# A change to a kernel

A Trainium2 kernel in raw Bass. Each change is traced through the code before it is run; then its result is given, and at the end why.

## The inputs

From the reference program:

~~~python
D_MODEL = 1024
BATCH = 1
SEQ = 256
DEPTH = 2
HEAD_DIM = 64
MOBA_HEADS = 8
SWA_HEADS = 8
SWA_KV_HEADS = 2
MOBA_WIDTH = MOBA_HEADS * HEAD_DIM
SWA_WIDTH = SWA_HEADS * HEAD_DIM
SWA_KV_WIDTH = SWA_KV_HEADS * HEAD_DIM
MIX_WIDTH = MOBA_WIDTH + SWA_WIDTH
IN_WIDTH = 3 * MOBA_WIDTH + SWA_WIDTH + 2 * SWA_KV_WIDTH
MOBA_BLOCK = 256
MOBA_TOPK = 3
MOBA_Q_CHUNK = 32
SWA_WINDOW = 128
D_FF = -(-8 * D_MODEL // (3 * 256)) * 256
ROPE_THETA = 10000.0
EPS = 1e-6
NEG_INF = -1e30
SPLIT_OFFSETS = [MOBA_WIDTH, 2 * MOBA_WIDTH, 3 * MOBA_WIDTH,
                 3 * MOBA_WIDTH + SWA_WIDTH, 3 * MOBA_WIDTH + SWA_WIDTH + SWA_KV_WIDTH]
kernel_name = "hymba_moba_swa_sink_sandwich_trunk"
_drawn_inputs = setup_inputs
def setup_inputs(seed: int = 0) -> dict:
    key = jax.random.key(seed)
    ks = jax.random.split(key, 16)
    f32 = jnp.float32
    def nrm(k, shape, scale):
        return jax.random.normal(k, shape, f32) * scale
    def gain(k, width):
        return 1.0 + 0.05 * jax.random.normal(k, (DEPTH, width), f32)
    return {
        "x": jax.random.normal(ks[0], (BATCH, SEQ, D_MODEL), f32),
        "w_in": nrm(ks[1], (DEPTH, D_MODEL, IN_WIDTH), D_MODEL ** -0.5),
        "b_in": nrm(ks[2], (DEPTH, IN_WIDTH), 0.02),
        "w_out": nrm(ks[3], (DEPTH, MIX_WIDTH, D_MODEL), MIX_WIDTH ** -0.5),
        "g_attn_pre": gain(ks[4], D_MODEL),
        "g_attn_post": gain(ks[5], D_MODEL),
        "g_moba_out": gain(ks[6], MOBA_WIDTH),
        "g_swa_out": gain(ks[7], SWA_WIDTH),
        "attn_sinks": nrm(ks[8], (DEPTH, SWA_HEADS), 0.5),
        "g_ffn_pre": gain(ks[9], D_MODEL),
        "g_ffn_post": gain(ks[10], D_MODEL),
        "w_gate": nrm(ks[11], (DEPTH, D_MODEL, D_FF), D_MODEL ** -0.5),
        "w_up": nrm(ks[12], (DEPTH, D_MODEL, D_FF), D_MODEL ** -0.5),
        "w_down": nrm(ks[13], (DEPTH, D_FF, D_MODEL), D_FF ** -0.5),
    }
def setup_inputs(seed=0):
    import zlib
    import numpy as np
    out = dict(_drawn_inputs(seed))
    spreads = {}
    factors = {'attn_sinks': 3.348}
    for name, (base, spread) in spreads.items():
        noise = np.random.default_rng([zlib.crc32(name.encode()), seed]).standard_normal(out[name].shape)
        drawn = base * np.exp(spread * noise) if base else spread * noise
        out[name] = __import__('jax').numpy.asarray(drawn.astype(out[name].dtype))
    for name, factor in factors.items():
        out[name] = (out[name] * factor).astype(out[name].dtype)
    return out
~~~

## The kernel

This version passes the check below. Parts that the changes do not touch are left out, as marked.

~~~python
from contextlib import ExitStack
import concourse.bass as bass
from concourse import mybir
F32 = mybir.dt.float32
F32R = mybir.dt.float32r
BF16 = mybir.dt.bfloat16
ACT = mybir.ActivationFunctionType
ALU = mybir.AluOpType
AX = mybir.AxisListType
P = 128
D = 1024
T = 2
SEQ = P * T
HEAD = 64
HEADS = 8
GROUP = HEADS * HEAD
KV = 2 * HEAD
IN = 4 * GROUP + 2 * KV
FF = 2816
BANK = 512
SCALE = HEAD ** -0.5
EPS = 1e-6
NEG = -1e30
MOBA, SWA = 0, 1
BLOCK = 2048
BLOCKS = [("in", 0, 8, 3 * GROUP + GROUP, 256)]
for col in (3 * GROUP, GROUP, 0, 2 * GROUP):
    BLOCKS += [("in", k, 4, col, BANK) for k in (0, 4)]
FIRST_OUT = len(BLOCKS)
BLOCKS += [("out", k, 4, col, BANK) for k in (4, 0) for col in (0, BANK)]
FIRST_FFN = len(BLOCKS)
FFN_CHUNKS = -(-FF // BANK)
for c in range(FF // BANK):
    BLOCKS += [(m, k, 4, c * BANK, BANK) for m in ("gate", "up") for k in (0, 4)]
LAST = FFN_CHUNKS - 1
LAST_COLS = FF - LAST * BANK
BLOCKS += [("both", k, 4, LAST * BANK, BANK) for k in (0, 4)]
FIRST_DOWN = len(BLOCKS)
KF = FF // P
KF_OWN = 20
BLOCKS += [("down", k, 2, 0, D) for k in range(0, KF, 2)]
NB = len(BLOCKS)
PROJ_COLS = [(4 * GROUP, 256), (3 * GROUP, BANK), (GROUP, BANK), (0, BANK), (2 * GROUP, BANK)]
EARLY = {0: ((0, 2), (2, 4), (4, 6), (6, 8)), 1: ((0, 2), (2, 4))}
RAW = 3
SLOTS = 4
SKIP_AT = 38
def slot(b, slots=SLOTS):
    return b % slots if b < SKIP_AT else (b - NB) % slots
def before(b, slots=SLOTS):
    c = b - 1
    while slot(c % NB, slots) != slot(b, slots):
        c -= 1
    return c
def freed_by(b):
    needs = [max(before(x) for x in range(c + 1)) for c in range(NB)]
    return [c for c in range(NB) if needs[c] == b]
def completes(b, t):
    m, k0, nk, col, n = BLOCKS[b]
    if m == "down":
        return [("down", t, c) for c in range(2)] if k0 + nk == KF else []
    if m == "out":
        return [("out", t, col // BANK)] if k0 == 0 else []
    if k0 + nk < D // P:
        return []
    return [("proj", (b + 1) // 2, t)] if m == "in" else [(m, col // BANK, t)]
ROUNDS = [(0, (0, 1, 2, 3)), (1, (0, 1)), (1, (2, 3))]
class Order:
    def __init__(self, names):
        self.names = list(names)
        self.at = {n: i for i, n in enumerate(self.names)}
        self.n = len(self.names)
        self.said = 0
    def tick(self, name):
        assert self.names[self.said % self.n] == name, (self.names[self.said % self.n], name)
        self.said += 1
    def before(self, L, name):
        return L * self.n + self.at[name]
    def done(self, L, name):
        return L * self.n + self.at[name] + 1
HOLDS = [[] for _ in range(8)]
# ... lines 82 to 104 left out
HOLDS[6] += [("ht", 0, 0, 0), ("qk", 0, 0), ("qk", 1, 0), ("qk", 0, 1), ("qk", 1, 1), ("qk", 2, 0), ("qk", 2, 1),
             ("qk", 3, 0), ("qk", 3, 1), ("mix", SWA, 0), ("mix", SWA, 1), ("mix", MOBA, 0), ("mix", MOBA, 1),
             ("ht", 1, 0, 0)]
HOLDS[7] += [("ht", 0, 1, 0), ("proj", 0, 1), ("pv", SWA, 0), ("pv", SWA, 1), ("pv", MOBA, 0), ("pv", MOBA, 1), ("ht", 1, 1, 0)]
BANK_OF = {name: b for b in range(8) for name in HOLDS[b]}
def trunk(nc, x_in, b_in, g_attn_pre, g_attn_post, g_moba, g_swa, sinks_in,
          g_ffn_pre, g_ffn_post, w_blocks, cos_in, sin_in, xT_first_in, xT_second_in, out):
    depth = b_in.shape[0]
    with ExitStack() as ctx:
        def sb(name, shape, dt=F32):
            return ctx.enter_context(nc.sbuf_tensor(name, shape, dt))
        def sem(name):
            return ctx.enter_context(nc.semaphore(name))
        x = sb("x", [P, T, D])
        actT = {s: sb("actT_" + s, [P, D // P, SEQ], F32R) for s in "hl"}
        fT = {s: sb("fT_" + s, [P, KF_OWN, SEQ], F32R) for s in "hl"}
        raw = sb("raw", [P, RAW, BLOCK])
        w = {s: sb("w_" + s, [P, SLOTS, BLOCK], F32R) for s in "hl"}
        bias = sb("bias", [P, 2, BANK])
        gain_ffn = bias[:].rearrange("p a n -> p (a n)")
        gain_a = sb("gain_a", [P, D])
        gain_b = sb("gain_b", [P, D])
        work = sb("work", [P, 11, BANK])
        stage = work[:, 0, :]
        roped = {(ci, t): work[:, 1 + (T * ci + t - T) % 3, :] for ci in range(1, 4) for t in range(T)}
        probs, probsT = ({(g, r): work[:, (at - 4 if (g, r) == (MOBA, 2) else at):][:, 0:2, :]
                          for g in (SWA, MOBA) for r in range(3)} for at in (4, 6))
        o = [work[:, 8 + t, :] for t in range(T)]
        roped.update({(0, t): o[t][:, 0:KV] for t in range(T)})
        rope_tmp = work[:, 10, :]
        y = [work[:, 0:2, :], work[:, 4:6, :]]
# ... lines 136 to 163 left out
        bank = [ctx.enter_context(nc.psum_tensor(f"bank{b}", [P, BANK], F32)) for b in range(8)]
# ... lines 165 to 178 left out
        raw_in = [sem(f"raw_in{r}") for r in range(RAW)]
# ... lines 180 to 182 left out
        hi_ready = sem("hi_ready")
        lo_ready = sem("lo_ready")
        block_used = sem("block_used")
# ... lines 186 to 201 left out
        rstd_o_ready = sem("rstd_o_ready")
        o_scaled = sem("o_scaled")
        eps_added = sem("eps_added")
        last_eps_ready = sem("last_eps_ready")
        last_sum_ready = sem("last_sum_ready")
        half_ready = sem("half_ready")
        squares_ready = [sem(f"squares_ready{t}") for t in range(T)]
        crossed_in = [sem(f"crossed_in{t}") for t in range(T)]
        f_hi_ready = sem("f_hi_ready")
        last_silu_ready = sem("last_silu_ready")
        f_lo_ready = sem("f_lo_ready")
        pool_step = sem("pool_step")
        dve_step = sem("dve_step")
        HELD = [Order(names) for names in HOLDS]
        RAW_IN = [Order([b for b in range(NB) if slot(b, RAW) == n]) for n in range(RAW)]
        USED = Order([b for b in range(NB) if not completes(b, T - 1)])
        tiles = [(ph, t) for ph in range(2) for t in range(T)]
        X_READY, ROWS, SQ_X, R_X, R_Y = (Order(tiles) for _ in range(5))
        SQ_Y = Order([(ph, t, c) for ph, t in tiles for c in range(2)])
        groups = [(SWA, 0), (SWA, 1), (MOBA, 0), (MOBA, 1)]
        O_READY, R_O, O_SCALED = (Order(groups) for _ in range(3))
        later = [(1, 1), (2, 0), (2, 1), (3, 0), (3, 1)]
        turns = [(0, 0), (1, 0), (0, 1)] + later
        def turned(L, key):
            return len(turns) * L + turns.index(key) + 1
        rounds = [(g, r) for g in (SWA, MOBA) for r in range(3)]
        MAX = Order([(g, r, j) for g, r in rounds for j in range(2)])
        PV = Order([(g, r, j) for g, r in rounds for j in range(2) if r == 1 or j == 0])
        SINK_ARG, SINK_EXP = Order([0, 1]), Order([0, 1])
        HIT = Order([("ht", 0, 0, 0), ("ht", 0, 0, 1), ("ht", 0, 1, 0), ("ht", 0, 1, 1), ("mix", SWA, 0),
                     ("mix", SWA, 1), ("mix", MOBA, 0), ("mix", MOBA, 1), ("ht", 1, 0, 0), ("ht", 1, 0, 1),
                     ("ht", 1, 1, 0), ("ht", 1, 1, 1)])
        F_PARTS = Order([(c, t) for c in range(FFN_CHUNKS) for t in range(T)])
        def transposed(name):
            if name[0] == "ht":
                return actT, 4 * name[3], 4, name[2]
            if name[0] == "mix":
                return actT, 4 * name[1], 4, name[2]
            if 4 * name[1] < KF_OWN:
                return fT, 4 * name[1], 4, name[2]
            return actT, 4 * name[1] - KF_OWN, KF - 4 * name[1], name[2]
        def f_blocks(c):
            return min(4, KF - 4 * c)
        def f_count(L, c):
            return L * FFN_CHUNKS + c + 1
        def f_view(c, t):
            return crossed[t][:, 0:f_blocks(c) * P].rearrange("p (i k b) -> p k i b", i=4, b=32)
        def f_part(s, c, t):
            dst, k, nk, _ = transposed(("ft", c, t))
            return dst[s][:, k:k + nk, tokens(t)].rearrange("p k (i b) -> p k i b", b=32)
        def early_cols(b, p):
            n = BLOCKS[b][4]
            return slice(EARLY[b][p][0] * n, EARLY[b][p][1] * n)
        def tokens(t):
            return slice(t * P, (t + 1) * P)
        def broadcast(row, width):
            return row.rearrange("(a n) -> a n", a=1).broadcast_to([P, width])
        block = ctx.enter_context(nc.Block())
        @block.sync
        def _(sp):
            def place_free(sem, count):
                sp.wait_ge(sem, count)
                sp.sem_inc(places_free, 1)
            def load_block(L, b, wait=True):
                r = slot(b, RAW)
                if wait:
                    place_free(lo_ready, L * NB + before(b, RAW) + 1)
                sp.dma_start(raw[:, r, :], w_blocks[L, b]).then_inc(raw_in[r], 16)
            def load_bias(L, ci):
                col, n = PROJ_COLS[ci]
                sp.dma_start(bias[:, ci % 2, 0:n], broadcast(b_in[L, col:col + n], n)).then_inc(bias_in[ci % 2], 16)
            def load_sinks(L):
                sp.dma_start(sinks[:].rearrange("p j i -> p (j i)"), broadcast(sinks_in[L], HEADS)
                             ).then_inc(sinks_loaded, 16)
            def projected(L, ci, t):
                name = ("proj", ci, t)
                place_free(drained[BANK_OF[name]], HELD[BANK_OF[name]].done(L, name) + 1)
            def load_part(b, p):
                cols = early_cols(b, p)
                sp.dma_start(raw[:, b, cols], w_blocks[0, b, :, cols]).then_inc(part_in.get((b, p), raw_in[b]), 16)
            sp.dma_start(xT_row[0], xT_first_in).then_inc(xT_in_done[0], 16)
            for p in range(4):
# ... lines 284 to 286 left out
            load_part(1, 1)
            load_block(0, 2, wait=False)
            load_bias(0, 0)
            sp.dma_start(cos[:], cos_in.rearrange("(t p) n -> p t n", p=P)).then_inc(tables_in, 16)
            sp.dma_start(sin[:], sin_in.rearrange("(t p) n -> p t n", p=P)).then_inc(tables_in, 16)
            sp.dma_start(x[:, 0, :], x_in[0, 0:P, :]).then_inc(x_in_done[0], 16)
            load_block(0, 3)
            sp.dma_start(x[:, 1, :], x_in[0, P:SEQ, :]).then_inc(x_in_done[1], 16)
            load_sinks(0)
            load_bias(0, 1)
# ... lines 297 to 328 left out
            sp.wait_ge(x_ready, X_READY.done(depth - 1, (1, 0)))
            sp.dma_start(out[0, tokens(0), :], x[:, 0, :]).then_inc(out_done, 16)
            for c in range(2):
                sp.wait_ge(half_ready, c + 1)
                cols = slice(c * BANK, (c + 1) * BANK)
                sp.dma_start(out[0, tokens(1), cols], x[:, 1, cols]).then_inc(out_done, 16)
            sp.wait_ge(out_done, 16 * 3)
        @block.gpsimd
        def _(pool):
# ... lines 338 to 353 left out
            nc.gpsimd.memset(eps, EPS).then_inc(const_ready, 1)
            pool.wait_ge(const_ready, 4)
            nc.gpsimd.affine_select(out=ident[:], in_=ident[:], compare_op=ALU.not_equal, fill=1.0, base=0,
                                    pattern=[[-1, P]], channel_multiplier=1).then_inc(const_ready, 1)
# ... lines 358 to 362 left out
            PER_LAYER = 12
            n_step = [0]
            def link(L, ins):
                n_step[0] += 1
                ins.then_inc(pool_step, 1)
                pool.wait_ge(pool_step, n_step[0])
            def rms_x(L, ph, t):
                pool.wait_ge(squares_x, SQ_X.done(L, (ph, t)))
                nc.gpsimd.tensor_tensor(ss_x[:, t:t + 1], ss_x[:, t:t + 1], eps, ALU.add).then_inc(eps_added, 1)
                pool.wait_ge(eps_added, R_X.done(L, (ph, t)))
                nc.gpsimd.tensor_tensor(rstd_x[:, t:t + 1], ss_x[:, t:t + 1], minus_half, ALU.pow
                                        ).then_inc(rstd_x_ready, 1)
                R_X.tick((ph, t))
            def rms_y(L, ph, t):
                pool.wait_ge(squares_y, SQ_Y.done(L, (ph, t, 0)))
                add = nc.gpsimd.tensor_tensor(ss_y[:, t, 0:1], ss_y[:, t, 0:1], eps, ALU.add)
                if (L, ph, t) == (depth - 1, 1, 1):
# ... lines 380 to 382 left out
                if (L, ph, t) == (depth - 1, 1, 1):
                    pool.wait_ge(last_sum_ready, 1)
                else:
                    pool.wait_ge(squares_y, SQ_Y.done(L, (ph, t, 1)))
                    link(L, nc.gpsimd.tensor_tensor(ss_y[:, t, 0:1], ss_y[:, t, 0:1], ss_y[:, t, 1:2], ALU.add))
                nc.gpsimd.tensor_tensor(rstd_y[:, t:t + 1], ss_y[:, t, 0:1], minus_half, ALU.pow
                                        ).then_inc(rstd_y_ready, 1)
                R_Y.tick((ph, t))
            def rms_o(L, g, t):
                b = BANK_OF["pv", g, t]
                pool.wait_ge(drained[b], HELD[b].done(L, ("pv", g, t)) + 1)
                link(L, nc.gpsimd.tensor_tensor(ss_o[:, t:t + 1], ss_o[:, t:t + 1], eps, ALU.add))
                nc.gpsimd.tensor_tensor(rstd_o[:, t:t + 1], ss_o[:, t:t + 1], minus_half, ALU.pow
                                        ).then_inc(rstd_o_ready, 1)
                R_O.tick((g, t))
            def exchange(L, c, t):
                pool.wait_ge(squares_ready[t], f_count(L, c))
                if L or c:
                    pool.wait_ge(f_lo_ready, F_PARTS.before(L, (c, t)) - 1)
                n = 32 * f_blocks(c)
                for i in range(4):
                    for j in range(4):
                        ins = nc.gpsimd.tensor_copy(crossed[t][32 * j:32 * j + 32, i * n:(i + 1) * n],
                                                    squares[t][32 * i:32 * i + 32, j * n:(j + 1) * n])
                ins.then_inc(crossed_in[t], 1)
            pool.wait_ge(const_ready, 8)
            rms_x(0, 0, 0)
            rms_x(0, 0, 1)
            for L in range(depth):
                rms_o(L, SWA, 0)
                rms_o(L, SWA, 1)
                rms_o(L, MOBA, 0)
                rms_o(L, MOBA, 1)
                rms_y(L, 0, 0)
                rms_x(L, 1, 0)
                rms_y(L, 0, 1)
                rms_x(L, 1, 1)
                for c in range(FFN_CHUNKS):
                    for t in range(T):
                        exchange(L, c, t)
                rms_y(L, 1, 0)
                if L < depth - 1:
                    rms_x(L + 1, 0, 0)
                rms_y(L, 1, 1)
                if L < depth - 1:
                    rms_x(L + 1, 0, 1)
                assert n_step[0] == (L + 1) * PER_LAYER - 2 * (L == depth - 1), n_step
        @block.scalar
        def _(act):
            def hi(L, b, wait=True):
                r = slot(b, RAW)
                act.wait_ge(raw_in[r], RAW_IN[r].done(L, b) * 16)
                last = before(b)
                if last < 0 and completes(last % NB, T - 1):
                    pass
                elif completes(last % NB, T - 1):
                    name = completes(last, T - 1)[-1]
                    act.wait_ge(full[BANK_OF[name]], HELD[BANK_OF[name]].done(L, name))
                elif wait:
                    act.wait_ge(block_used, USED.done(L, last % NB) + (USED.n if last >= 0 else 0))
                nc.scalar.activation(w["h"][:, slot(b), :], raw[:, r, :], ACT.Copy).then_inc(hi_ready, 1)
            def hi_early(b, p):
                cols = early_cols(b, p)
                act.wait_ge(part_in.get((b, p), raw_in[b]), 16)
                nc.scalar.activation(w["h"][:, b, cols], raw[:, b, cols], ACT.Copy
                                     ).then_inc(hi_part.get((b, p), hi_ready), 1)
            def hiT_early(t, k0, k1):
                if k0 == 0:
                    act.wait_ge(xT_in_done[t], 16)
                for k in range(k0, k1):
                    nc.scalar.activation(actT["h"][:, k, tokens(t)], xT[t][:, k, :], ACT.Copy, scale=gT[:, k:k + 1]
                                         ).then_inc(hiT_first[t], 1)
            def after(L, b):
                for c in freed_by(b):
                    hi(L, c)
            def hiT(L, name):
                b = BANK_OF[name]
                dst, k, nk, t = transposed(name)
                act.wait_ge(full[b], HELD[b].done(L, name))
                nc.scalar.activation(dst["h"][:, k:k + nk, tokens(t)],
                                     bank[b][:, 0:nk * P].rearrange("p (k n) -> p k n", k=nk), ACT.Copy
                                     ).then_inc(hiT_ready, 1)
                HIT.tick(name)
            def hi_f(L, c, t):
                act.wait_ge(crossed_in[t], f_count(L, c))
                nc.scalar.activation(f_part("h", c, t), f_view(c, t), ACT.Copy).then_inc(f_hi_ready, 1)
                F_PARTS.tick((c, t))
            def sum_x(L, ph, t):
                into = junk[ph][t] if (L, ph) != (0, 0) else work[:, 9 * t, :].bitcast(BF16)
                nc.scalar.activation(into, x[:, t, :], ACT.Square, scale=D ** -0.5,
                                     accum_out=ss_x[:, t:t + 1]).then_inc(squares_x, 1)
                SQ_X.tick((ph, t))
            def sum_y(L, ph, t, halves=(0, 1)):
                for c in halves:
                    name = ("down" if ph else "out", t, c)
                    b = BANK_OF[name]
                    act.wait_ge(full[b], HELD[b].done(L, name))
                    nc.scalar.activation(y[t][:, c, :], bank[b][:], ACT.Square, scale=D ** -0.5,
                                         accum_out=ss_y[:, t, c:c + 1]).then_inc(squares_y, 1)
                    SQ_Y.tick((ph, t, c))
            def keep_qk(L, ci, t):
                b = BANK_OF["qk", ci, t]
                act.wait_ge(full[b], HELD[b].done(L, ("qk", ci, t)))
                dst = (kT[SWA], qT[SWA], kT[MOBA], qT[MOBA])[ci]
                n = dst.shape[1]
                nc.scalar.activation(dst[:, :, tokens(t)], bank[b][:, 0:n * P].rearrange("p (i n) -> p i n", i=n),
                                     ACT.Copy).then_inc(drained[b], 1)
            def exps(L, g, r):
                t, pairs = ROUNDS[r]
                keys = P * (t + 1)
                for j in range(2):
                    b = BANK_OF["scores", g, r, j]
                    act.wait_ge(max_ready, MAX.done(L, (g, r, j)))
                    if (g, r) not in ((SWA, 0), (MOBA, 2)):
                        pg, pr = rounds[rounds.index((g, r)) - 1]
                        act.wait_ge(full[4 + j], HELD[4 + j].done(L, ("pt", pg, pr, j)))
                    for n, i in enumerate(pairs):
                        last = nc.scalar.activation(probs[g, r][:, j, n * keys:(n + 1) * keys],
# ... lines 501 to 504 left out
            def keep_probsT(L, g, r):
                for j in range(2):
                    b = BANK_OF["pt", g, r, j]
                    act.wait_ge(full[b], HELD[b].done(L, ("pt", g, r, j)))
                    if (g, r) not in ((SWA, 0), (MOBA, 2)):
                        pg, pr = rounds[rounds.index((g, r)) - 1]
                        if j == 0 or pr == 1:
                            act.wait_ge(probsT_used, PV.done(L, (pg, pr, j)))
                        else:
                            act.wait_ge(full[7], HELD[7].done(L, ("pv", pg, ROUNDS[pr][0])))
                    nc.scalar.activation(probsT[g, r][:, j, :], bank[b][:], ACT.Copy).then_inc(drained[b], 1)
            def sink_exps(L, t):
                act.wait_ge(sink_arg_ready, SINK_ARG.done(L, t))
                nc.scalar.activation(sink_exp[:], sink_exp[:], ACT.Exp).then_inc(sink_exp_ready, 1)
                SINK_EXP.tick(t)
            def sum_o(L, g, t):
                b = BANK_OF["pv", g, t]
                act.wait_ge(o_ready, O_READY.done(L, (g, t)))
                nc.scalar.activation(bank[b][:], o[t], ACT.Square, scale=GROUP ** -0.5, accum_out=ss_o[:, t:t + 1]
                                     ).then_inc(drained[b], 1)
            def silus(L, c, t):
                n = min(BANK, FF - c * BANK)
                name = ("gate" if c < LAST else "both", c, t)
                b = BANK_OF[name]
                act.wait_ge(full[b], HELD[b].done(L, name))
                if c == 0:
                    act.wait_ge(rstd_x_ready, R_X.done(L, (1, t)))
                else:
                    bu = BANK_OF["up", c - 1, t]
                    act.wait_ge(drained[bu], HELD[bu].done(L, ("up", c - 1, t)) + 1)
                nc.scalar.activation(silu[t][:, 0:n], bank[b][:, 0:n], ACT.Silu, scale=rstd_x[:, t:t + 1]
                                     ).then_inc(drained[b] if c < LAST else last_silu_ready, 1)
# ... lines 537 to 545 left out
            hi_early(1, 1)
            hi(0, 2, wait=False)
            act.wait_ge(x_in_done[0], 16)
            sum_x(0, 0, 0)
            hi(0, 3)
            act.wait_ge(x_in_done[1], 16)
            act.wait_ge(full[BANK_OF["proj", 0, 0]], HELD[BANK_OF["proj", 0, 0]].done(0, ("proj", 0, 0)))
            sum_x(0, 0, 1)
            for L in range(depth):
# ... lines 555 to 606 left out
                after(L, 9)
                act.wait_ge(x_ready, X_READY.done(L, (0, 0)))
                sum_x(L, 1, 0)
                after(L, 10)
# ... lines 611 to 615 left out
                after(L, 12)
                act.wait_ge(x_ready, X_READY.done(L, (0, 1)))
                sum_x(L, 1, 1)
                hiT(L, ("ht", 1, 1, 0))
# ... lines 620 to 645 left out
                if L < depth - 1:
                    hi(L + 1, 0)
                    act.wait_ge(x_ready, X_READY.done(L, (1, 0)))
                    sum_x(L + 1, 0, 0)
                    hiT(L + 1, ("ht", 0, 0, 0))
                    hiT(L + 1, ("ht", 0, 0, 1))
                    hi(L + 1, 1)
                    hi(L + 1, 2)
                sum_y(L, 1, 1)
                if L < depth - 1:
                    hi(L + 1, 3)
                    act.wait_ge(x_ready, X_READY.done(L, (1, 1)))
                    sum_x(L + 1, 0, 1)
        @block.vector
        def _(dve):
            PER_LAYER = 14
            n_step = [0]
            def link(L, ins):
                n_step[0] += 1
                ins.then_inc(dve_step, 1)
                dve.wait_ge(dve_step, n_step[0])
            def lo(L, b):
                dve.wait_ge(hi_ready, L * NB + b + 1)
                nc.vector.tensor_tensor(w["l"][:, slot(b), :], raw[:, slot(b, RAW), :],
                                        w["h"][:, slot(b), :].bitcast(F32), ALU.subtract).then_inc(lo_ready, 1)
            def after(L, b):
                for c in freed_by(b):
                    lo(L, c)
            def lo_early(b, p):
                cols = early_cols(b, p)
                if (b, p) in hi_part:
                    dve.wait_ge(hi_part[b, p], 1)
                else:
                    dve.wait_ge(hi_ready, b + 1)
                nc.vector.tensor_tensor(w["l"][:, b, cols], raw[:, b, cols], w["h"][:, b, cols].bitcast(F32),
                                        ALU.subtract).then_inc(lo_part.get((b, p), lo_ready), 1)
            def loT_early(t, k0, k1):
                for k in range(k0, k1):
                    dve.wait_ge(hiT_first[t], k + 1)
                    nc.vector.scalar_tensor_tensor(actT["l"][:, k, tokens(t)], xT[t][:, k, :], gT[:, k:k + 1],
                                                   actT["h"][:, k, tokens(t)].bitcast(F32), ALU.mult, ALU.subtract
                                                   ).then_inc(loT_first[t], 1)
            def loT(L, name):
                b = BANK_OF[name]
                dst, k, nk, t = transposed(name)
                dve.wait_ge(hiT_ready, HIT.done(L, name))
                nc.vector.tensor_tensor(dst["l"][:, k:k + nk, tokens(t)],
                                        bank[b][:, 0:nk * P].rearrange("p (k n) -> p k n", k=nk),
                                        dst["h"][:, k:k + nk, tokens(t)].bitcast(F32), ALU.subtract
                                        ).then_inc(drained[b], 1)
            def scale_rows(L, ph, t):
                if ph == 0:
                    dve.wait_ge(gain_a_in, L * 3 * 16)
                else:
                    dve.wait_ge(gain_ffn_in, (L + 1) * 16)
                gain = gain_ffn if ph else gain_a[:]
                nc.vector.tensor_tensor(y[t].rearrange("p a n -> p (a n)"), x[:, t, :], gain, ALU.mult
                                        ).then_inc(rows_ready, 1)
                ROWS.tick((ph, t))
# ... lines 705 to 723 left out
            def rotate(L, ci, t, n):
# ... lines 725 to 729 left out
                if (ci, t) in ((2, 1), (3, 0), (3, 1)):
                    past = {(2, 1): (1, 0), (3, 0): (1, 1), (3, 1): (2, 0)}[ci, t]
                    held = BANK_OF[("qk", *past)]
                    dve.wait_ge(full[held], HELD[held].done(L, ("qk", *past)))
                dve.wait_ge(drained[b], HELD[b].done(L, ("proj", ci, t)) + 1)
                whole = [P, heads, 2, half]
# ... lines 736 to 747 left out
            def maxima(L, g, r):
# ... lines 749 to 759 left out
                for j in range(2):
                    b = BANK_OF["scores", g, r, j]
                    dve.wait_ge(full[b], HELD[b].done(L, ("scores", g, r, j)))
                    for q, head in enumerate(pairs):
                        own = bank[b][:, q * keys:(q + 1) * keys]
                        ins = nc.vector.tensor_tensor_reduce(
                            own, own, mask, -SCALE, neg_sinks[:, j, head:head + 1] if g == SWA else -NEG,
                            ALU.add, ALU.min, neg_max[:, g, t, j, head:head + 1])
                    ins.then_inc(max_ready, 1)
                    MAX.tick((g, r, j))
                if g == SWA and r != 1:
# ... lines 771 to 787 left out
            def scale_o(L, g, t):
                if (g, t) == (SWA, 0):
                    dve.wait_ge(gain_a_in, (L * 3 + 2) * 16)
                dve.wait_ge(rstd_o_ready, R_O.done(L, (g, t)))
                nc.vector.scalar_tensor_tensor(o[t], o[t], rstd_o[:, t:t + 1], gain_a[:, g * GROUP:(g + 1) * GROUP],
                                               ALU.mult, ALU.mult).then_inc(o_scaled, 1)
                O_SCALED.tick((g, t))
# ... lines 795 to 807 left out
            def update_x(L, ph, t):
                b = BANK_OF["down" if ph else "out", t, 1]
                dve.wait_ge(drained[b], HELD[b].done(L, ("down" if ph else "out", t, 1)) + 1)
                dve.wait_ge(rstd_y_ready, R_Y.done(L, (ph, t)))
                nc.vector.scalar_tensor_tensor(x[:, t, :], y[t].rearrange("p a n -> p (a n)"), rstd_y[:, t:t + 1],
                                               x[:, t, :], ALU.mult, ALU.add).then_inc(x_ready, 1)
                X_READY.tick((ph, t))
            def finish_x():
                name = ("down", 1, 1)
                b = BANK_OF[name]
                dve.wait_ge(drained[b], HELD[b].done(depth - 1, name) + 1)
                dve.wait_ge(rstd_y_ready, R_Y.done(depth - 1, (1, 1)))
                for c in range(2):
                    cols = slice(c * BANK, (c + 1) * BANK)
                    nc.vector.scalar_tensor_tensor(x[:, 1, cols], y[1][:, c, :], rstd_y[:, 1:2], x[:, 1, cols],
                                                   ALU.mult, ALU.add).then_inc(half_ready, 1)
            def swiglu(L, c, t):
# ... lines 825 to 833 left out
                if c:
                    dve.wait_ge(squares_ready[t], f_count(L, c - 1))
                up = bank[b][:, 0:n] if c < LAST else bank[b][:, n:2 * n]
                nc.vector.scalar_tensor_tensor(f[t][:, 0:n], up, rstd_x[:, t:t + 1], silu[t][:, 0:n],
                                               ALU.mult, ALU.mult).then_inc(drained[b], 1)
            def squares_f(L, c, t):
                name = ("up" if c < LAST else "both", c, t)
                b = BANK_OF[name]
                n = P * f_blocks(c)
                dve.wait_ge(drained[b], HELD[b].done(L, name) + 1)
                if L or c:
                    dve.wait_ge(crossed_in[t], f_count(L, c) - 1)
                nc.vector.transpose(squares[t][:, 0:n].rearrange("p (j k b) -> p j k b", j=4, b=32),
                                    f[t][:, 0:n].rearrange("p (k j b) -> p j k b", j=4, b=32)
                                    ).then_inc(squares_ready[t], 1)
            def lo_f(L, c, t):
                dve.wait_ge(f_hi_ready, F_PARTS.done(L, (c, t)))
                nc.vector.tensor_tensor(f_part("l", c, t), f_view(c, t), f_part("h", c, t).bitcast(F32), ALU.subtract
                                        ).then_inc(f_lo_ready, 1)
            nc.vector.memset(still, 0.0).then_inc(still_ready, 1)
            dve.wait_ge(xT_in_done[0], 16)
            loT_early(0, 0, 4)
            lo_early(0, 0)
            lo_early(0, 1)
            loT_early(0, 4, 6)
            lo_early(0, 2)
            loT_early(0, 6, 8)
            lo_early(0, 3)
            dve.wait_ge(xT_in_done[1], 16)
            loT_early(1, 0, 8)
            lo_early(1, 0)
            lo_early(1, 1)
            lo(0, 2)
# ... lines 867 to 991 left out
        def _(pe):
            def claim(L, name):
                b = BANK_OF[name]
                HELD[b].tick(name)
                pe.wait_ge(drained[b], HELD[b].before(L, name) + 1)
                return bank[b]
            def landed(L, name):
                b = BANK_OF[name]
                pe.wait_ge(drained[b], HELD[b].done(L, name) + 1)
            def multiply(L, t, b, halves=(0, 1)):
                m, k0, nk, col, n = BLOCKS[b]
                first = k0 == (4 if m == "out" else 0)
                final = completes(b, t)
                if m == "in":
                    names = [("proj", (b + 1) // 2, t)]
                elif m == "down":
                    names = [("down", t, c) for c in range(2)]
                elif m == "out":
                    names = [("out", t, col // BANK)]
                else:
                    names = [(m, col // BANK, t)]
                if halves[0] == 0:
                    if t == 0:
                        pe.wait_ge(lo_ready, L * NB + b + 1)
                    if first:
                        for name in names:
                            claim(L, name)
                left, at = (fT, k0) if m == "down" else (actT, k0)
                if m == "down" and k0 >= KF_OWN:
                    left, at = actT, k0 - KF_OWN
                n = min(n, BANK)
                right = {s: w[s][:, slot(b), :].rearrange("p (k n) -> p k n", k=nk) for s in "hl"}
                steps = [(k, s, r, name) for k in range(halves[0] * nk // 2, (halves[-1] + 1) * nk // 2)
                         for s, r in (("h", "h"), ("h", "l"), ("l", "h")) for name in names]
                if final:
                    steps.sort(key=lambda step: names.index(step[3]))
                for k, s, r, name in steps:
                    c = name[2] if m == "down" else 0
                    ins = nc.tensor.matmul(bank[BANK_OF[name]][:, 0:n], left[s][:, at + k, tokens(t)],
                                           right[r][:, k, c * BANK:c * BANK + n],
                                           start=first and k == 0 and (s, r) == ("h", "h"),
                                           stop=name in final and k == nk - 1 and (s, r) == ("l", "h"))
                    if name in final and k == nk - 1 and (s, r) == ("l", "h"):
                        ins.then_inc(full[BANK_OF[name]], 1)
                if t == T - 1 and halves[-1] == 1 and not final:
                    ins.then_inc(block_used, 1)
                    USED.tick(b)
            def early(b, t, p, *products, last=False):
                name = ("proj", b, t)
                nk, n = BLOCKS[b][2], BLOCKS[b][4]
                right = {s: w[s][:, b, :].rearrange("p (k n) -> p k n", k=nk) for s in "hl"}
                for s, r in products:
                    if (b, p) in hi_part:
                        pe.wait_ge((lo_part if r == "l" else hi_part)[b, p], 1)
                    else:
                        pe.wait_ge(lo_ready if r == "l" else hi_ready, b + 1)
                    for k in range(*EARLY[b][p]):
                        first = k == 0 and (s, r) == ("h", "h")
                        if first:
                            claim(0, name)
                        pe.wait_ge((loT_first if s == "l" else hiT_first)[t], k + 1)
                        ins = nc.tensor.matmul(bank[BANK_OF[name]][:, 0:n], actT[s][:, k, tokens(t)], right[r][:, k, :],
                                               start=first,
                                               stop=last and (s, r) == products[-1] and k == nk - 1)
                return ins
            def warm(n):
                pe.wait_ge(still_ready, 1)
                for _ in range(n):
                    nc.tensor.matmul(bank[5][:], still[:, 0:P], still[:, P:P + BANK], start=True, stop=True)
            def transpose(L, name, src, n):
                out_ = claim(L, name)
                for q in range(n):
                    ins = nc.tensor.transpose(out_[:, q * P:(q + 1) * P], src(q), ident[:])
                ins.then_inc(full[BANK_OF[name]], 1)
            def rows(L, ph, t):
                pe.wait_ge(rows_ready, ROWS.done(L, (ph, t)))
                for half in range(2):
                    transpose(L, ("ht", ph, t, half), lambda q: y[t][:, half, q * P:(q + 1) * P], 4)
            def qk(L, ci, t):
                pe.wait_ge(rotated, turned(L, (ci, t)))
                transpose(L, ("qk", ci, t), lambda q: roped[ci, t][:, q * P:(q + 1) * P], 1 if ci == 0 else 4)
            def scores(L, g, r):
# ... lines 1074 to 1080 left out
                for n, i in enumerate(pairs):
                    for j in range(2):
# ... lines 1083 to 1087 left out
                        if last:
                            ins.then_inc(full[b], 1)
            def probs_transposed(L, g, r, j):
                landed(L, ("scores", g, r, j))
                transpose(L, ("pt", g, r, j), lambda q: probs[g, r][:, j, q * P:(q + 1) * P], 4)
            def values(L, g, r, j):
# ... lines 1094 to 1102 left out
                for n, i in enumerate(pairs):
                    h = 4 * j + i
                    cols = slice(h * HEAD, (h + 1) * HEAD) if g == MOBA else slice(j * HEAD, (j + 1) * HEAD)
                    for kb in range(blocks):
                        at = (n * blocks + kb) * P
                        for side in range(4):
                            rows = slice(side * 32, (side + 1) * 32)
                            ins = nc.tensor.matmul(bank[b][rows, h * HEAD:(h + 1) * HEAD],
                                                   probsT[g, r][:, j, at + side * 32:at + (side + 1) * 32],
                                                   v[g][:, kb, cols], start=kb == 0, stop=kb == blocks - 1,
                                                   tile_position=(0, side * 32))
                if j == 1 and r != 1:
                    ins.then_inc(full[b], 1)
                else:
                    ins.then_inc(probsT_used, 1)
                    PV.tick((g, r, j))
            def mix(L, g, t):
                pe.wait_ge(o_scaled, O_SCALED.done(L, (g, t)))
                transpose(L, ("mix", g, t), lambda q: o[t][:, q * P:(q + 1) * P], 4)
            def f_landed(L, c):
                pe.wait_ge(f_lo_ready, F_PARTS.done(L, (c, T - 1)))
            def rows_landed(L, ph, t):
                for half in range(2):
                    landed(L, ("ht", ph, t, half))
            hh, hl, lh = ("h", "h"), ("h", "l"), ("l", "h")
            warm(15)
            for t in range(T):
                early(0, t, 0, hh, lh, hl)
                early(0, t, 1, hh, lh, hl)
                early(0, t, 2, hh, lh, hl)
                early(0, t, 3, hh, lh, hl, last=True).then_inc(full[BANK_OF["proj", 0, t]], 1)
            early(1, 0, 0, hh, lh)
            early(1, 1, 0, hh, lh)
            early(1, 0, 0, hl)
            early(1, 1, 0, hl)
            early(1, 0, 1, hh, lh)
            early(1, 1, 1, hh, lh)
            early(1, 0, 1, hl)
            early(1, 1, 1, hl).then_inc(block_used, 1)
            USED.tick(1)
            pe.wait_ge(const_ready, 8)
            for L in range(depth):
                if L == 0:
# ... lines 1146 to 1269 left out
def kernel(**inputs):
# ... lines 1271 to 1281 left out
    for b, (m, k, nk, col, n) in enumerate(BLOCKS):
# ... lines 1283 to 1293 left out
    args = [nc.dram_tensor("in_" + n, a.shape, mybir.dt.from_np(a.dtype), kind="ExternalInput").ap()
            for n, a in arrays.items()]
    args.append(nc.dram_tensor("out", (1, SEQ, D), F32, kind="ExternalOutput").ap())
# ... lines 1297 to 1300 left out
~~~

## The check

Each version is built for the chip and then run in the instruction-level simulator with its race detector on. The run must end, and the outputs must be finite and agree with the reference within bounds. A version can fail by a data race, a semaphore race, a deadlock, NaN or inf, wrong values, a read of memory that it has not written, or a refusal by the build. The simulator fills memory that was never written with NaN and refuses most reads of bytes that still belong to an earlier tile. The race detector takes semaphore waits and drains, with what follows from them, as order. Queue order serves between TensorE's matmuls and transposes, except in the row-tile case below; on another engine it does not order a compute instruction's write after an earlier compute instruction's read, whatever the distance. It also counts as data races, when nothing orders them, two engines on one PSUM bank and 32-partition quadrant, reads included; two matmuls from different row tiles of one tiling mode into one bank and quadrant; and two Pool instructions in which different Q7 cores both read or both write the same 16 partitions, the cores being counted from each operand's start partition. A wait on an engine's compute instruction covers its earlier compute instructions. Most reads of SBUF or PSUM bytes last written under another tensor's name are refused, padding included.

## Change 1, to the kernel above

~~~diff
--- before.py
+++ after.py
@@ -37,9 +37,11 @@
 BLOCKS += [("both", k, 4, LAST * BANK, BANK) for k in (0, 4)]
 FIRST_DOWN = len(BLOCKS)
 KF = FF // P
-KF_OWN = 20
+WHOLE_CHUNKS = 2
+WHOLE_KF = 4 * WHOLE_CHUNKS
 BLOCKS += [("down", k, 2, 0, D) for k in range(0, KF, 2)]
 NB = len(BLOCKS)
+WHOLE = range(FIRST_DOWN, FIRST_DOWN + WHOLE_KF // 2)
 PROJ_COLS = [(4 * GROUP, 256), (3 * GROUP, BANK), (GROUP, BANK), (0, BANK), (2 * GROUP, BANK)]
 EARLY = {0: ((0, 2), (2, 4), (4, 6), (6, 8)), 1: ((0, 2), (2, 4))}
 RAW = 3
@@ -117,7 +119,8 @@
             return ctx.enter_context(nc.semaphore(name))
         x = sb("x", [P, T, D])
         actT = {s: sb("actT_" + s, [P, D // P, SEQ], F32R) for s in "hl"}
-        fT = {s: sb("fT_" + s, [P, KF_OWN, SEQ], F32R) for s in "hl"}
+        fT = {s: sb("fT_" + s, [P, KF - WHOLE_KF, SEQ], F32R) for s in "hl"}
+        fT_whole = sb("fT_whole", [P, WHOLE_KF, SEQ])
         raw = sb("raw", [P, RAW, BLOCK])
         w = {s: sb("w_" + s, [P, SLOTS, BLOCK], F32R) for s in "hl"}
         bias = sb("bias", [P, 2, BANK])
@@ -237,9 +240,7 @@
                 return actT, 4 * name[3], 4, name[2]
             if name[0] == "mix":
                 return actT, 4 * name[1], 4, name[2]
-            if 4 * name[1] < KF_OWN:
-                return fT, 4 * name[1], 4, name[2]
-            return actT, 4 * name[1] - KF_OWN, KF - 4 * name[1], name[2]
+            return fT, 4 * name[1] - WHOLE_KF, min(4, KF - 4 * name[1]), name[2]
         def f_blocks(c):
             return min(4, KF - 4 * c)
         def f_count(L, c):
@@ -247,6 +248,8 @@
         def f_view(c, t):
             return crossed[t][:, 0:f_blocks(c) * P].rearrange("p (i k b) -> p k i b", i=4, b=32)
         def f_part(s, c, t):
+            if c < WHOLE_CHUNKS:
+                return fT_whole[:, 4 * c:4 * c + 4, tokens(t)].rearrange("p k (i b) -> p k i b", b=32)
             dst, k, nk, _ = transposed(("ft", c, t))
             return dst[s][:, k:k + nk, tokens(t)].rearrange("p k (i b) -> p k i b", b=32)
         def early_cols(b, p):
@@ -264,8 +267,11 @@
                 sp.sem_inc(places_free, 1)
             def load_block(L, b, wait=True):
                 r = slot(b, RAW)
-                if wait:
-                    place_free(lo_ready, L * NB + before(b, RAW) + 1)
+                past = before(b, RAW)
+                if wait and past % NB in WHOLE:
+                    place_free(block_used, USED.n + USED.done(L + past // NB, past % NB))
+                elif wait:
+                    place_free(lo_ready, L * NB + past + 1)
                 sp.dma_start(raw[:, r, :], w_blocks[L, b]).then_inc(raw_in[r], 16)
             def load_bias(L, ci):
                 col, n = PROJ_COLS[ci]
@@ -430,6 +436,9 @@
         @block.scalar
         def _(act):
             def hi(L, b, wait=True):
+                if b in WHOLE:
+                    act.sem_inc(hi_ready, 1)
+                    return
                 r = slot(b, RAW)
                 act.wait_ge(raw_in[r], RAW_IN[r].done(L, b) * 16)
                 last = before(b)
@@ -666,6 +675,9 @@
                 dve.wait_ge(dve_step, n_step[0])
             def lo(L, b):
                 dve.wait_ge(hi_ready, L * NB + b + 1)
+                if b in WHOLE:
+                    dve.sem_inc(lo_ready, 1)
+                    return
                 nc.vector.tensor_tensor(w["l"][:, slot(b), :], raw[:, slot(b, RAW), :],
                                         w["h"][:, slot(b), :].bitcast(F32), ALU.subtract).then_inc(lo_ready, 1)
             def after(L, b):
@@ -848,6 +860,9 @@
                                     ).then_inc(squares_ready[t], 1)
             def lo_f(L, c, t):
                 dve.wait_ge(f_hi_ready, F_PARTS.done(L, (c, t)))
+                if c < WHOLE_CHUNKS:
+                    dve.sem_inc(f_lo_ready, 1)
+                    return
                 nc.vector.tensor_tensor(f_part("l", c, t), f_view(c, t), f_part("h", c, t).bitcast(F32), ALU.subtract
                                         ).then_inc(f_lo_ready, 1)
             nc.vector.memset(still, 0.0).then_inc(still_ready, 1)
@@ -1011,14 +1026,26 @@
                 else:
                     names = [(m, col // BANK, t)]
                 if halves[0] == 0:
-                    if t == 0:
+                    if t == 0 and b in WHOLE:
+                        pe.wait_ge(raw_in[slot(b, RAW)], RAW_IN[slot(b, RAW)].done(L, b) * 16)
+                    elif t == 0:
                         pe.wait_ge(lo_ready, L * NB + b + 1)
                     if first:
                         for name in names:
                             claim(L, name)
-                left, at = (fT, k0) if m == "down" else (actT, k0)
-                if m == "down" and k0 >= KF_OWN:
-                    left, at = actT, k0 - KF_OWN
+                left, at = (fT, k0 - WHOLE_KF) if m == "down" else (actT, k0)
+                if b in WHOLE:
+                    part = raw[:, slot(b, RAW), :].rearrange("p (k n) -> p k n", k=nk)
+                    for k in range(nk):
+                        for name in names:
+                            c = name[2]
+                            ins = nc.tensor.matmul(bank[BANK_OF[name]][:], fT_whole[:, k0 + k, tokens(t)],
+                                                   part[:, k, c * BANK:(c + 1) * BANK],
+                                                   start=first and k == 0, stop=False)
+                    if t == T - 1:
+                        ins.then_inc(block_used, 1)
+                        USED.tick(b)
+                    return
                 n = min(n, BANK)
                 right = {s: w[s][:, slot(b), :].rearrange("p (k n) -> p k n", k=nk) for s in "hl"}
                 steps = [(k, s, r, name) for k in range(halves[0] * nk // 2, (halves[-1] + 1) * nk // 2)
~~~

### Trace

1. Hunks in order.
 - `KF_OWN` goes. `WHOLE_KF = 8`, and `WHOLE` names four down blocks.
 - `fT` h/l becomes [P,14,SEQ], and `fT_whole` [P,8,SEQ] in F32 is new.
 - `transposed` and `f_part` send chunks 0 and 1 to `fT_whole` and the rest to `fT`.
 - `load_block` waits on `block_used` when the earlier tenant of a raw slot is whole.
 - `hi`, `lo` and `lo_f` become bare `sem_inc` on `hi_ready`, `lo_ready` and `f_lo_ready` for whole parts.
 - `multiply` waits on `raw_in`, and multiplies `fT_whole` by `raw` in fp32.

2. Numbers. There are 9 "in" blocks, so `FIRST_OUT` is 9 and `FIRST_FFN` is 13. Five chunks of four blocks reach 33 and "both" adds two, so `FIRST_DOWN` is 35. With eleven down blocks, `NB` is 46 and `WHOLE` is 35..38. Raw slots of 34..41 are 1, 2, 0, 1, 1, 2, 0, 1, because `SKIP_AT` is 38. Weight slots of 34..41 are 2, 3, 0, 1, 0, 1, 2, 3.

3. Space: old `fT` took 2·20·256·4 = 40960 bytes per partition. The new tensors take 2·14·1024 + 8192 = 36864. That shrinks.

4. Are the indices right? Chunk 2 has 4·2−8 = 0. Chunk 5 has 20−8 = 12 with `min(4, 2)` = 2, ending at 14. Block 39 has k0 = 8 and `at` = 0; block 45 has k0 = 20 and `at` = 12. For whole block 38, k0+k is 6 and 7, inside 8. Every column of `fT_whole` is written by `hi_f` for c = 0, 1 and t = 0, 1. These close.

5. Do the matmul operands hold up? Stationary is [128,128] F32 and moving is [128,512] F32, both in SBUF, with the output one full bank. The Trainium skill gives 128×512 as the moving limit for all dtypes. `start` is set only for block 35, k = 0, once per bank; later products accumulate, and block 45 still supplies the final increment. Raw bytes are whole fp32 weights, so the sum is at least as exact as the three split products.

6. Does raw-slot reuse wait for PE? Earlier tenants are 38→37, 39→35, 40→36 and 41→38. `USED` has 4+2+10+1+10 = 27 names, and includes 35..38 since `completes` is empty there. The passing `hi` uses `USED.done(L, last) + USED.n` for a non-negative `last`, the same value as the new `place_free`. The whole path increments and ticks at t = T−1. The initial offset's line is left out, but the formula matches. Load 38 waits for PE on 37, whose own load precedes it; no cycle appears in the printed lines. Any call with split `halves` for a down block is left out.

7. Are the remaining `hi` waits right? hi(39) has `before` 37, hi(41) has 35 and hi(42) has 38, all through `block_used`, whose counts still arrive. hi(40) has 34, through `full`. The weight slots are really free by then.

8. `lo_f` for c = 0, 1: DVE waits for `f_hi_ready`, then its sequencer increments `f_lo_ready`. The wait covers the ACT write, so PE and Pool are ordered behind it. The next real increment, `lo_f(2,0)`, follows the bare ones. At the layer change the previous real one, chunk 5, has been consumed by PE for the down product, on which DVE then waits in `update_x`. That semaphore stays in order.

9. Now `hi_ready`. The last real increment before the bare ones is `hi(L,34)`: `nc.scalar.activation(...).then_inc(hi_ready, 1)`, attached to completion over 2048 elements. `hi(L,35)` is now `act.sem_inc(hi_ready, 1); return`, with no wait left: the `raw_in` and `block_used` waits that stood there are skipped. Can the bare increment overtake? The Trainium skill's PSUM page says a sequencer instruction waits only for prior ones to be dispatched, and that an increment on a trailing one is no completion signal. So without an intervening wait, `hi_ready` can reach L·46+35 while activation 34 is running.

10. Who waits for that value? `lo(L,34)` waits `hi_ready >= L*46+35` and reads `w["h"]` slot 2. Either increment can meet it. Does a wait between the two close it? `needs` gives 34→30 and 35→31, so they are issued from `after(L,30)` and `after(L,31)`, in ACT lines that are left out. A `silus(4,t)` there waits for gate chunk 4 and for `drained` of up chunk 3. Both concern work upstream of hi(34), and neither follows from its completion. A `hi_f(3,t)` waits on squares of chunk 3, also upstream. `hi_f(4,t)` would depend on a later silu, but chunk 4's up product needs block 32, past 31. No printed line supplies an order.

11. The DVE mirror: lo(34) is `tensor_tensor(...).then_inc(lo_ready, 1)`, and lo(35) waits `hi_ready >= L*46+36`, then does `dve.sem_inc(lo_ready, 1)`. Value 36 on `hi_ready` does not say that lo(34) has finished. So `lo_ready` can reach L·46+35 before lo(34) completes. Two waits use that value: PE for block 34 at t = 0, and `load_block(L,37)`, whose earlier tenant is 34 in raw slot 1. An early pass lets PE read an unfinished `w["l"]` and the DMA overwrite raw under the subtraction. Whether some left-out DVE wait on its own later result stands between is not shown.

12. Correction of scope: the other bare pairs are harmless. 35, 36, 37 and 38 follow one another on one sequencer, and activation 39 completes after the increment for 38. Only the 34 to 35 step is exposed, in each layer, on both engines.

13. Other reuse: `fT_whole` is rewritten in layer 1 after ACT has waited for the down banks' `full`, which covers PE's earlier reads. `actT` no longer receives chunk 5, which removes a hazard.

14. Weighing: shapes, space, raw reuse and arithmetic hold. The riskiest places are the bare increments on `hi_ready` and `lo_ready` right after completion-attached ones. The waits at L·46+35 can be met by two different increments, and the data races behind them follow from that. Left-out waits between blocks 30 and 31 could still order them. The forecast is a semaphore race, with a pass the main alternative.

Verdict before the run: it fails with a semaphore race (chance of passing: 36 in 100).

### Result

The version failed with a semaphore race.

~~~text
SemaphoreRace: Activation (I-1294) increments semaphore 134:hi_ready from 35 to 36 and is not ordered after DVE (I-2072)'s wait for it >= 33, which can be met by Activation (I-1281) (incremented it to 33) and also by this update: on hardware the wait may pass after either.
~~~

## Trying a fix

Step 9 found it: I-1294, raising `hi_ready` from 35 to 36, is the bare increment of `hi(0, 35)`. I-1281 is `hi(0, 32)`, and the wait for 33 is `lo(0, 32)`, so even that activation can be overtaken. Step 11 names the mirror in `lo`. Both need own-count waits.

~~~diff
--- before.py
+++ after.py
@@ -438,4 +438,5 @@
             def hi(L, b, wait=True):
                 if b in WHOLE:
+                    act.wait_ge(hi_ready, L * NB + b)
                     act.sem_inc(hi_ready, 1)
                     return
@@ -677,4 +678,5 @@
                 dve.wait_ge(hi_ready, L * NB + b + 1)
                 if b in WHOLE:
+                    dve.wait_ge(lo_ready, L * NB + b)
                     dve.sem_inc(lo_ready, 1)
                     return
~~~

Each bare increment now follows a wait for exactly the `L * NB + b` increments before it, so it comes after every increment that an earlier wait counted. Blocks go in ascending order, so neither new wait needs a later event. No count or space changes. The main risk was hidden: load 38 reuses the raw slot of 37, and a left-out PE order that takes 38 before both tiles of 37 would deadlock. A pass is the likelier end. Chance of passing: 66 in 100.

The patched version passed the check.

The run confirms that with both own-count waits no race is reported and no deadlock occurs; the patched version was not run on a chip. The patch cures the fault and keeps the change. It gives up the bare increments' freedom to run ahead of pending activations and subtractions. The wait in `lo` was not tested alone. That blocks go in ascending order rests partly on left-out calls of `after`; the pass bears it out.

## Why change 1 failed

The deciding rule comes from the Trainium skill's PSUM page: a sequencer semaphore operation waits only for earlier instructions to be dispatched, whereas an increment attached to an engine instruction fires on completion. Before the change, each increment of `hi_ready` and `lo_ready` was attached to an activation or a subtraction, and these complete in order on their engine. By the page's rule a chip is exposed too; how often the early pass would occur there is not run.

The trace in hindsight. Step 9 decided it: the bare `sem_inc` can overtake unfinished activations.

Step 12 is false in "Only the 34 to 35 step is exposed": the message names the wait for 33, so block 32's activation is exposed to block 35's increment as well. Its reason for calling the later bare increments harmless is also too weak: that 36 to 38 follow 35 on one sequencer does not by itself order them after activation 34. Recounted, the slot numbers, the 27 `USED` names and the byte totals hold.

Step 10 rested partly on left-out ACT lines around blocks 30 and 31; the result settles that nothing there orders the increment after `lo(0,32)`'s wait or after the activation that this wait counts.

Step 11's mirror fault on `lo_ready` is not named by the message and was not run alone, since the patched version mends both places at once. Step 8's verdict on `f_lo_ready` is borne out: the patched version keeps those bare increments as they were and passes. So is step 6's finding of no cycle in the reuse of raw slots.

To carry over. When engine work is dropped but its count is kept by a bare `sem_inc`, check every still-pending wait on that semaphore, not only the one just below: the increment can stand in for an earlier completion unless it is ordered after that wait or after the increments that the wait counts.
